# A layer step with RWKV and GLA mixing and a feed-forward block

A Trainium2 kernel in Tile, and a series of changes to it. Each change is traced through the code, then its result is given.

The kernel runs 1024 prompt tokens in two halves of 512, with 32 sample tokens (eight sequences of four) joined to the first half. Projections split fp32 operands into F32R high and low parts and accumulate three matmuls per K tile in PSUM. Python generators wrapped as threads interleave the emission of projections, the RWKV chains of eight `Pair` objects and the GLA work; named events and the modelled tensor time `pe.t` decide whose code comes next. For the mixing, PSUM is divided into two banks each for the tags `g` and `t` and one each for `r`, `s`, `o` and `og`. Tile supplies the semaphores and slots that order the engines.

## The inputs

The reference program's inputs, by name, type and shape:

~~~text
x_prompt: float32 [1, 1024, 1024]
x_sample: float32 [8, 4, 1024]
state_rwkv: float32 [1, 8, 8, 64, 64]
state_shift: float32 [1, 8, 1, 1792]
state_gla: float32 [1, 8, 4, 64, 128]
state_conv: float32 [1, 8, 2, 2816]
w_in: float32 [1, 1024, 3344]
tok_mu: float32 [1, 1792]
w0: float32 [1, 512]
w_lora_up: float32 [1, 64, 512]
a0: float32 [1, 512]
a_lora_up: float32 [1, 64, 512]
g_lora_up: float32 [1, 128, 512]
k_k: float32 [1, 512]
k_a: float32 [1, 512]
r_k: float32 [1, 8, 64]
lnx_g: float32 [1, 512]
lnx_b: float32 [1, 512]
vres_bias: float32 [0, 512]
vres_down: float32 [0, 512, 32]
vres_up: float32 [0, 32, 512]
gla_f_up: float32 [1, 16, 256]
gla_f_bias: float32 [1, 256]
gla_norm_g: float32 [1, 128]
w_out: float32 [1, 1024, 1024]
ln1_g: float32 [1, 1024]
ln1_b: float32 [1, 1024]
w_up: float32 [1, 1024, 5632]
conv_w: float32 [1, 3, 2816]
conv_b: float32 [1, 2816]
w_down: float32 [1, 2816, 1024]
ln2_g: float32 [1, 1024]
ln2_b: float32 [1, 1024]
~~~

## The kernel

This version passes the check below. Parts that the changes do not touch are left out, as marked.

~~~python
import math
from contextlib import ExitStack
import concourse.bass as bass
import concourse.tile as tile
from concourse import mybir
from concourse.masks import make_identity
from concourse._compat import with_exitstack
F32 = mybir.dt.float32
F32R = mybir.dt.float32r
I32 = mybir.dt.int32
AF = mybir.ActivationFunctionType
ALU = mybir.AluOpType
AX = mybir.AxisListType
PSUM = bass.MemoryType.PSUM
P = 128
D = 1024
KT = 8
NP = 1024
NB = 8
NS = 4
NSAM = NB * NS
NT = NP + NSAM
NSHIFT = 14
DFF = 2816
NF = DFF // P
CH = 64
ALPHA = 2.0 ** 0.25
LN_EPS = 1e-5
GN_EPS = 64e-5
RMS_EPS = 1e-5
DEC = math.exp(-0.5)
HALVES = ((0, 544, ((0, 272), (272, 544))), (512, 512, ((0, 512),)))
V_MU, V_W0, V_A0, V_KK, V_KA, V_RK, V_LG, V_LB, V_FB, V_NG = (
    0, 14, 18, 22, 26, 30, 34, 38, 42, 44)
NV = 45
# ... lines 36 to 44 left out
):
# ... lines 46 to 49 left out
        def count(self, k, m, n, passes):
            mode = tuple(next(r for r in (32, 64, P) if x <= r) for x in (k, m))
            share = max(0.25, mode[0] * mode[1] / (P * P) * (2 if mode == (64, 64) else 1))
            load = m / 1200.0
            if mode != self.mode:
                self.t += 0.1 + load
                self.mode = mode
            self.t += passes * max(share * n / 2400.0 * passes, share * load, 0.013)
        def matmul(self, out, lhsT, rhs, **kw):
            self.count(lhsT.shape[0], math.prod(lhsT.shape[1:]), math.prod(rhs.shape[1:]),
                       2 if rhs.dtype == F32 else 1)
            return nc.tensor.matmul(out, lhsT, rhs, **kw)
        def transpose(self, out, in_, idn):
            self.count(P, P, 2 * in_.shape[0], 1)
            return nc.tensor.transpose(out, in_, idn)
    pe = TensorE()
    cp = ctx.enter_context(tc.tile_pool(name="cp", bufs=1))
    right = ExitStack()
    p1 = right.enter_context(tc.tile_pool(name="p1", bufs=1, side="right"))
    def rtok(t0):
        return x_prompt[0, t0:t0 + P, :] if t0 < NP else x_sample.rearrange("b t d -> (b t) d")
    def ytok(t0):
        return y_p[0, t0:t0 + P, :] if t0 < NP else y_s.rearrange("b t d -> (b t) d")
    def f(ap):
        return ap.bitcast(F32)
    ident = cp.tile([P, P], F32, name="ident")
    make_identity(nc, ident)
    mask = p1.tile([P, P], F32, name="mask")
    rep32 = p1.tile([P, 68 + NB], F32, name="rep32")
    smask, seqp, mhalf, mrow = rep32[:, 0:64], rep32[:, 64:72], rep32[:, 72:74], rep32[:, 74:76]
    seqf = p1.tile([P, NB, NB, NS], F32, name="seqf")
    ones2 = p1.tile([P, P], F32, name="ones2")
    cmat = p1.tile([P, P], F32, name="cmat")
    sel2 = p1.tile([P, 2], F32, name="sel2")
    smk = p1.tile([P, 544], mybir.dt.bfloat16, name="smk")
    eps = cp.tile([P, 3], F32, name="eps")
# ... lines 86 to 89 left out
    vec = p1.tile([P, NV], F32, name="vec")
    omu = p1.tile([P, NSHIFT], F32, name="omu")
    oka = p1.tile([P, 4], F32, name="oka")
    hwa = p1.tile([P, 8], F32, name="hwa")
    hng = p1.tile([P, 1], F32, name="hng")
    sst = p1.tile([P, NSHIFT, NB], F32, name="sst")
    nsh = p1.tile([P, NSHIFT, 9], F32, name="nsh")
    halo = p1.tile([P, NSHIFT], F32, name="halo")
    def col(j):
        return vec[:, j:j + 1]
    L1, L2, POST, PY, GY, IY, SLOT = 0.6, 0.4, 7.0, 2.0, 0.9, 1.0, 1.4
    R_PRIO = (0, 2, 2, 1, 4.0, 5, 6, 7)
    G_PRIO = (-4.0, 0.5, 7.5, 9.0)
    drp = ctx.enter_context(tc.tile_pool(name="drp", bufs=1, space=bass.MemoryType.DRAM))
    od = [drp.tile([P, KT, 512], F32, name=f"od{i}") for i in range(2)]
    obs = cp.tile([P, KT, NSAM], F32, name="obs")
    sbon = p1.tile([P, 4, NSAM], F32, name="sbon")
    cx = ExitStack()
    psx = ExitStack()
    p2 = cx.enter_context(tc.tile_pool(name="p2", bufs=1))
    px = cx.enter_context(tc.tile_pool(name="px", bufs=1))
    pg = ctx.enter_context(tc.tile_pool(name="pg", bufs=2, space=PSUM))
    pt = ctx.enter_context(tc.tile_pool(name="pt", bufs=2, space=PSUM))
    pr = psx.enter_context(tc.tile_pool(name="pr", bufs=1, space=PSUM))
    pss = psx.enter_context(tc.tile_pool(name="pss", bufs=1, space=PSUM))
    po = psx.enter_context(tc.tile_pool(name="po", bufs=1, space=PSUM))
    events = set()
    class Thread:
        def __init__(self, gen):
            self.gen, self.due, self.blocked, self.alive, self.free, self.prio = gen, 0.0, None, True, True, 0.0
            self.pe = True
        def ready(self):
            if self.blocked == "lock":
                return "lock" not in events
            if self.blocked in events or isinstance(self.blocked, float) and self.blocked <= pe.t:
                self.blocked = None
            return self.alive and self.blocked is None
        def step(self):
# ... lines 128 to 138 left out
            elif item[0] == "done":
                events.add(item[1])
            elif item[0] in ("wait", "until"):
                self.blocked = item[1]
                self.free = True
# ... lines 144 to 174 left out
    def s1(shape, name, i):
        return rr_.tile(shape, F32, name=name, tag=f"s{i}")
    def win_load(c0, k0, m=P):
        raw = px.tile([P, 4, m], F32, name="wraw", tag="wraw", bufs=3)
        sp.dma_start(raw, w_in[0, 128 * k0:128 * k0 + 512, c0:c0 + m].rearrange("(k p) c -> p k c", p=P))
        return raw
    def win_tile(c0, m=P, raws=(None, None)):
        out = []
        for raw, k0 in zip(raws, (0, 4)):
            raw = raw or win_load(c0, k0, m)
            wh = px.tile([P, 4, m], F32R, name="wh", tag="wh", bufs=4)
            act.copy(wh, raw)
            wl = px.tile([P, 4, m], F32R, name="wl", tag="wl", bufs=4)
            pool.tensor_tensor(wl, raw, f(wh), ALU.subtract)
            out += [(wh[:, j, :], wl[:, j, :]) for j in range(4)]
        return out
    def gemm(ps, ws, s, e, m=P):
        for k in range(KT):
            wh, wl = ws[k]
            o = ps[:m, 0:e - s]
            pe.matmul(o, wh, xh[:, k, s:e], start=k == 0, stop=False)
            yield 0
            pe.matmul(o, wh, xl[:, k, s:e], start=False, stop=False)
            yield 0
            pe.matmul(o, wl, xh[:, k, s:e], start=False, stop=k == KT - 1)
            yield 0
    def gtile():
        return pg.tile([P, 512], F32, name="g", tag="g")
    def otile(tag="o"):
        return po.tile([P, 512], F32, name="ops" + tag, tag=tag)
    def ttile():
        return pt.tile([P, 512], F32, name="t", tag="t")
    def s3(ap):
        return ap.rearrange("p (b t) -> p b t", t=NS)
    def c3(ap):
        return ap[:, 0:512].rearrange("p (c t) -> p c t", t=CH)
    def rsqrt_ln(out, src, bias, scale):
        act.activation(out, src, AF.Ln, bias=bias, scale=scale)
        act.activation(out, out, AF.Exp, scale=-0.5)
    def rows_rsqrt(cols, n, v0, v1, op0, op1):
        ps = ttile()
        for j in range((n + P - 1) // P):
            w = min(P, n - P * j)
            for sq, sel, c in cols:
                m = sel.shape[1]
                pe.matmul(ps[0:w, 2 * j + c:2 * j + c + m], sq[:, P * j:P * j + w], sel, start=True, stop=True)
        st = p1.tile([P, 3, 10], F32, name="rst", tag="rst", bufs=2)
# ... lines 222 to 231 left out
        return y
    def pair_rsqrt(sq, n, *ops):
        y = rows_rsqrt([(sq, sel2, 0)], n, *ops)
        act.copy(sq[:, 0:512].rearrange("p (a c) -> p a c", c=64), y[:, 0:8].unsqueeze(2).to_broadcast([P, 8, 64]))
        return y
    def pair_spread(ye):
        ps = ttile()
        for j in range(4):
            pe.transpose(ps[:, j * P:(j + 1) * P], ye[:, j * P:(j + 1) * P], ident)
        return ps
    class Pair:
        def __init__(self, i):
            self.i, self.p, self.H = i, i % 4, Hs[i // 4]
    def rwkv_inverse(Q):
        E = Q.E
        dl = rr_.tile([P, 16, 32], F32, name="dl", tag="iA")
# ... lines 248 to 253 left out
        l1 = rr_.tile([P, 16, 32], F32, name="l1", tag="iB")
        dve.transpose(l1.rearrange("p a b -> p (a b)"), dl.rearrange("p a b -> p (a b)"))
        mlo, mhi = mhalf[:, 0:1], mhalf[:, 1:2]
        lt = rr_.tile([P, 512], F32, name="lt", tag="iC")
# ... lines 258 to 261 left out
        tm = rr_.tile([P, 256], F32, name="tm", tag="iD")[:, 0:225].rearrange("p (a b) -> p a b", a=15)
# ... lines 263 to 270 left out
        z = rr_.tile([P, 16, 32], F32, name="z", tag="iA")
# ... lines 272 to 274 left out
        tx = rr_.tile([P, 16, 32], F32, name="tx", tag="iB")
        dve.transpose(tx.rearrange("p a b -> p (a b)"), z.rearrange("p a b -> p (a b)"))
        t16 = rr_.tile([P, 8, 32], F32, name="t16", tag="iD")
        act.copy(t16.rearrange("p c (b t) -> p c b t", b=2),
                 tx[:, :, 0:16].rearrange("p t (b c) -> p c b t", b=2))
        z = rr_.tile([P, 16, 32], F32, name="z2", tag="iA")
        dve.tensor_scalar_mul(z[:, :, 0:16], ttr, mlo)
        dve.tensor_scalar_mul(z[:, :, 16:32], ttr, mhi)
        xx = rr_.tile([P, 16, 32], F32, name="xx", tag="iB")
        dve.transpose(xx.rearrange("p a b -> p (a b)"), z.rearrange("p a b -> p (a b)"))
        x32 = rr_.tile([P, 8, 32], F32, name="x32", tag="iE")
        act.copy(x32.rearrange("p c (b t) -> p c b t", b=2),
                 xx[:, :, 0:16].rearrange("p t (b c) -> p c b t", b=2))
        ty = rr_.tile([P, 2, 8, 32], F32, name="ty", tag="iA")
# ... lines 289 to 346 left out
    def rwkv_values(Q):
        E, UV, bkT = Q.E, Q.UV, Q.bkT
        Q.RU = rr_.tile([P, 8, 64], F32, name="RU", tag="RU")
        Q.YS = rr_.tile([P, 8, 64], F32, name="YS", tag="YS")
# ... lines 351 to 365 left out
    def rwkv_chunks(Q):
        E, UV, bkT, ar, pcs, RU, YS = Q.E, Q.UV, Q.bkT, Q.ar, Q.pcs, Q.RU, Q.YS
        osb = Q.osb = p1.tile([P, 512], F32, name="osb", tag="gosb")
        Ss = [srw[Q.p]] + [YS[:, c, :] for c in range(8)]
        def spread(j):
            for h in range(2):
                pool.tensor_copy(az[j % 2][own[h], :, oth[h]], ar[own[h], 2 * j:2 * j + 2, 0, :])
# ... lines 373 to 375 left out
        for c in range(8):
            S = Ss[c]
            pS = rr_.tile([P, 64], F32, name="pS", tag="pS")
            pool.tensor_tensor(pS, S, pcs[:, c:c + 1].to_broadcast([P, 64]), ALU.mult)
            pool.tensor_tensor(pS, pS, YS[:, c, :], ALU.add)
            rp = pr.tile([P, 512], F32, name="rp", tag="r")
# ... lines 382 to 384 left out
            Rt = rr_.tile([P, 64], F32, name="Rt", tag="Rt")
            dve.tensor_tensor(Rt, rp[:, 0:64], RU[:, c, :], ALU.add)
            yield ("off", L1)
            up = pr.tile([P, 512], F32, name="up", tag="r")
# ... lines 389 to 391 left out
            sps = pss.tile([P, 512], F32, name="sps", tag="s")
# ... lines 393 to 410 left out
    def rwkv_tail(Q):
        p, on = Q.p, Q.osb
        sq = p1.tile([P, 512], F32, name="sqo", tag="sqo")
        yield 1.0
        oc = ttile()
        pe.matmul(oc, cmat, on, start=True, stop=True)
        act.activation(sq, oc, AF.Square)
        act.copy(on, oc)
        yield 1.5
        pair_rsqrt(sq, 512, 1.0 / 64, GN_EPS, ALU.mult, ALU.add)
        yield 4.0
        rs = pair_spread(sq)
        dve.scalar_tensor_tensor(on, on, col(V_LG + p), rs, ALU.mult, ALU.mult)
        dve.scalar_tensor_tensor(on, on, col(V_LB + p), Q.bon, ALU.add, ALU.add)
# ... lines 425 to 430 left out
    def rwkv_samples(g):
        nat = [pl.tile([P, 4, P], F32, name=f"nat{a}", tag=f"qa{a}") for a in range(2)]
        s0t = pl.tile([P, 2, NB, 64], F32, name="s0t", tag="SV0")
        ue = pl.tile([P, 2, NB, 64], F32, name="ue", tag="SV1")
        ax = pl.tile([P, 2, NB, NSAM], F32, name="ax", tag="kt")
        small = pl.tile([P, 4, 2, 64], F32, name="small", tag="gos2", bufs=2)
        Es, suv, sbt, Rs = [small[:, i] for i in range(4)]
        us = pl.tile([P, 2, 2, 64], F32, name="us", tag="gos2", bufs=2)
        Us = [us[:, 0], us[:, 1]]
# ... lines 440 to 445 left out
        for a in range(2):
            ps = ttile()
            for b in range(4):
                pe.transpose(ps[:, b * P:(b + 1) * P], nat[a][:, b, :], ident)
            act.copy(s0t[:, a].rearrange("p b v -> p (b v)"), ps)
            dve.tensor_tensor(ax[:, a], sar[:, 2 * g + a, 0:1, :].to_broadcast([P, NB, NSAM]),
                              seqf.rearrange("p a b t -> p a (b t)"), ALU.mult)
        ps = ttile()
        for a in range(2):
            p = 2 * g + a
            for h in range(2):
                r = slice(64 * h, 64 * h + 64)
                pe.matmul(ps[r, 64 * a:64 * a + 64], sbk[r, p].rearrange("p a b -> p (a b)"),
                          sar[r, p].rearrange("p a b -> p (a b)"), start=True, stop=True,
                          tile_position=(64 * h, 64 * h))
        dve.tensor_tensor(Es, ps[:, 0:128].rearrange("p (a t) -> p a t", a=2),
                          smask.unsqueeze(1).to_broadcast([P, 2, 64]), ALU.mult)
        yield 1.0
        ps = ttile()
        for a in range(2):
            p = 2 * g + a
            pe.transpose(ps[0:32, a * P:(a + 1) * P], sv[:, p, :], ident)
            pe.transpose(ps[0:64, (2 + a) * P:(3 + a) * P], sbk[:, p].rearrange("p a b -> p (a b)"), ident)
        psv = ps.rearrange("p (i a c) -> p i a c", i=2, a=2)
        for h in range(2):
            hs = slice(64 * h, 64 * h + 64)
            act.copy(suv[64 * h + 32:64 * h + 64], psv[0:32, 0, :, hs])
            act.copy(sbt[hs], psv[0:64, 1, :, hs])
        yield 1.5
        rp = pr.tile([P, 512], F32, name="rp", tag="r")
        for a in range(2):
            for h in range(2):
                r = slice(64 * h, 64 * h + 64)
                o = slice(64 * h, 64 * h + 32)
                kr = slice(64 * h + 32, 64 * h + 64)
                for b in range(NB):
                    pe.matmul(rp[o, 64 * a:64 * a + 64], ax[r, a, b, :], s0t[r, a, b, :], start=b == 0, stop=False,
                              tile_position=(64 * h, 64 * h))
                pe.matmul(rp[o, 64 * a:64 * a + 64], Es[kr, a, 0:32], suv[kr, a, :], start=False, stop=True,
                          tile_position=(64 * h + 32, 64 * h))
        rpv = rp[:, 0:128].rearrange("p (a v) -> p a v", a=2)
        for h in range(2):
            o = slice(64 * h, 64 * h + 32)
            act.copy(Rs[o], rpv[o])
        yield 1.0
        cur = Rs
        for it in range(3):
            up = pr.tile([P, 512], F32, name="up", tag="r")
            upv = up[:, 0:128].rearrange("p (a v) -> p a v", a=2)
            nx = suv if it == 2 else Us[it]
            for h in range(2):
                o = slice(64 * h, 64 * h + 32)
                for a in range(2):
                    pe.matmul(up[o, 64 * a:64 * a + 64], Es[o, a, 0:32], cur[o, a, :], start=True, stop=True,
                              tile_position=(64 * h, 64 * h))
                dve.tensor_tensor(nx[o], Rs[o], upv[o], ALU.add)
            cur = nx
            yield 1.0
        ops = otile("og")
        for a in range(2):
            p = 2 * g + a
            for h in range(2):
                r = slice(64 * h, 64 * h + 64)
                for b in range(NB):
                    pe.matmul(ops[r, 32 * a + NS * b:32 * a + NS * b + NS], s0t[r, a, b, :],
                              sar[r, p, 1, NS * b:NS * b + NS], start=b == 0, stop=False,
                              tile_position=(64 * h, 64 * h), skip_group_check=True)
                pe.matmul(ops[r, 32 * a:32 * a + 32], suv[r, a, :], Es[r, a, 32:64], start=False, stop=True,
                          tile_position=(64 * h, 64 * h), skip_group_check=True)
            dve.tensor_tensor(ue[:, a], suv[:, a:a + 1, :].to_broadcast([P, NB, 64]),
                              seqp.unsqueeze(2).to_broadcast([P, NB, 64]), ALU.mult)
        ons = pl.tile([P, 4, NSAM * 2], F32, name="ons", tag="kT")
        osb, sq, on = ons[:, 0], ons[:, 1], ons[:, 2]
        act.copy(osb, ops[:, 0:64])
        yield 1.0
        oc = ttile()
        pe.matmul(oc[:, 0:64], cmat, osb, start=True, stop=True)
        act.activation(sq, oc[:, 0:64], AF.Square)
        act.copy(osb, oc[:, 0:64])
        for a in range(2):
            p = 2 * g + a
            sps = pss.tile([P, 512], F32, name="sps", tag="s")
            for h in range(2):
                r = slice(64 * h, 64 * h + 64)
                pe.matmul(sps[r, :], sbt[r, a, :], ue[r, a].rearrange("p a b -> p (a b)"), start=True, stop=True,
                          tile_position=(64 * h, 64 * h))
            dve.tensor_tensor(s0t[:, a], s0t[:, a], sps.rearrange("p (b v) -> p b v", b=NB), ALU.add)
            pool.tensor_tensor(s0t[:, a], s0t[:, a], spc[:, p, :].unsqueeze(2).to_broadcast([P, NB, 64]), ALU.mult)
        yield 1.0
        vp = ttile()
# ... lines 536 to 559 left out
    def gla_chain(gp, hf, st):
        qa, ep, kT, S, n, blocks = st["qa"], st["ep"], st["kT"], st["S"], st["n"], st["blocks"]
        osb = [pl.tile([P, 544], F32, name="gosb", tag="gos2", bufs=2) for h in range(2)]
        for c in range(8):
            if c % 4 == 0:
                ops = otile("og")
            pS = pl.tile([P, P], F32, name="gpS", tag="gpS", bufs=2)
            sps = pss.tile([P, 512], F32, name="gsps", tag="s")
# ... lines 568 to 586 left out
        sqs = [pl.tile([P, 544], F32, name="gsq", tag=f"qa{h}") for h in range(2)]
# ... lines 588 to 593 left out
        for h in range(2):
            t = osb[h]
            for s in range(0, n, 512):
                e = min(s + 512, n)
                rs = ttile()
                for r in range(s, e, P):
                    w, c = min(P, n - r), r // P * 2 + h
                    pe.transpose(rs[:, r - s:r - s + w], y[0:w, c:c + 1].to_broadcast([w, P]), ident[0:w, 0:w])
                dve.scalar_tensor_tensor(t[:, s:e], t[:, s:e], hng, rs[:, 0:e - s], ALU.mult, ALU.mult)
            pool.tensor_tensor(t[:, 0:n], t[:, 0:n], st["sg"][h][:, 0:n], ALU.mult)
# ... lines 604 to 607 left out
    def gla_samples(gp, st, osb):
        qa, ep, kT, S, kt_ = st["qa"], st["ep"], st["kT"], st["S"], st["kt"]
        s0 = st["s0"]
        ps = ttile()
        As = pl.tile([P, 32], F32, name="As", tag="As")
        for h in range(2):
            r = slice(64 * h, 64 * h + 64)
            o = slice(64 - 64 * h, 96 - 64 * h)
            pe.matmul(ps[o, 0:32], kt_[r, 512:544], qa[h][r, 512:544], start=True, stop=True,
                      tile_position=(64 * h, 64 - 64 * h))
            dve.tensor_tensor(As[o, :], ps[o, 0:32], smask[o, 32:64], ALU.mult)
        yield 1.0
        for h in range(2):
            r = slice(64 * h, 64 * h + 64)
            o = slice(64 - 64 * h, 96 - 64 * h)
            ops = otile("og")
            for b in range(NB):
                pe.matmul(ops[:, NS * b:NS * b + NS], s0[b // 4][r, b % 4, :],
                          qa[h][r, 512 + NS * b:512 + NS * b + NS], start=b == 0, stop=False,
                          tile_position=(64 * h, 0), skip_group_check=True)
            pe.matmul(ops[:, 0:32], S[h][o, 8, :], As[o, :], start=False, stop=True,
                      tile_position=(64 - 64 * h, 0), skip_group_check=True)
            act.copy(osb[h][:, 512:544], ops[:, 0:32])
        yield 1.0
        pcb = s3(ep[:, 512:544])[:, :, NS - 1]
        for j in range(2):
            ve = pl.tile([P, 4, P], F32, name="ve", tag="vb")
            sps = pss.tile([P, 512], F32, name="gsps", tag="s")
            for h in range(2):
                r = slice(64 * h, 64 * h + 64)
                o = slice(64 - 64 * h, 96 - 64 * h)
                dve.tensor_tensor(ve[o], S[h][o, 8:9, :].to_broadcast([32, 4, P]),
                                  seqp[o, 4 * j:4 * j + 4].unsqueeze(2).to_broadcast([32, 4, P]), ALU.mult)
                pe.matmul(sps[r, :], kT[o, 8, :], ve[o].rearrange("p a b -> p (a b)"),
                          start=True, stop=True, tile_position=(64 - 64 * h, 64 * h))
            sb = s0[j]
            dve.tensor_tensor(sb, sb, sps.rearrange("p (b v) -> p b v", b=4), ALU.add)
            pool.tensor_tensor(sb, sb, pcb[:, 4 * j:4 * j + 4].unsqueeze(2).to_broadcast([P, 4, P]), ALU.mult)
            for h in range(2):
                sp.dma_start(gla_s[0, 4 * j:4 * j + 4, 2 * gp + h].rearrange("b k v -> k b v"),
                             sb[64 * h:64 * h + 64])
            yield 1.0
    xh = px.tile([P, KT, 544], F32R, name="xh")
    xl = px.tile([P, KT, 544], F32R, name="xl")
    class Half:
        pass
    def shifted(H, c0, xs, ws=None):
        ft = c0 // P
        ws = ws or win_tile(c0)
        mu, halo_ = col(V_MU + ft), halo[:, ft:ft + 1]
        def add_prev(out, prev):
            dve.scalar_tensor_tensor(out, prev, mu, out, ALU.mult, ALU.add)
        for s, e in H.blocks:
            ps = gtile()
            yield from gemm(ps, ws, s, e)
            ep = min(e, 512)
            m = ep - s
            act.activation(xs[:, s:e], ps[:, 0:e - s], AF.Identity, scale=omu[:, ft:ft + 1])
            add_prev(xs[:, s + 1:ep], ps[:, 0:m - 1])
            add_prev(xs[:, s:s + 1], halo_)
            dve.tensor_copy(halo_ if H.base + ep < NP else nsh[:, ft, 0:1], ps[:, m - 1:m])
            if e > 512:
                pv, xv = s3(ps[:, 512 - s:544 - s]), s3(xs[:, 512:544])
                add_prev(xv[:, :, 1:], pv[:, :, 0:NS - 1])
                add_prev(xv[:, :, 0], sst[:, ft, :])
                dve.tensor_copy(nsh[:, ft, 1:9], pv[:, :, NS - 1])
    def small_mm(H, terms, fn):
        for s, e in H.blocks:
            ps = gtile()
            for i, (lhsT, rhs) in enumerate(terms):
                pe.matmul(ps[:, 0:e - s], lhsT, rhs[:, s:e], start=i == 0, stop=i == len(terms) - 1)
            fn(ps[:, 0:e - s], s, e)
            yield (e - s) / 600.0
    def load_x(H, between=None):
        tiles = []
        for g in range(2):
            for t0 in range(0, H.n, P):
                w, i = min(P, H.n - t0), len(tiles)
                if H.sam:
                    xt = (px.tile([P, 512], F32, name="xt", tag=("wh", "wl")[i // 4], bufs=4) if i < 8 else
                          p2.tile([P, 512], F32, name="xt", tag=("e1", "e3")[i - 8]))
                else:
                    tag, bufs = (("wraw", 3), ("wh", 4), ("wl", 4))[i % 3]
                    xt = px.tile([P, 512], F32, name="xt", tag=tag, bufs=bufs)
                sp.dma_start(xt[:w, :], rtok(H.base + t0 if t0 < 512 else NP)[:, 512 * g:512 * g + 512])
                tiles.append((t0, w, g, xt))
            if between:
                between(4 * g)
        yield ("until", pe.t + 3.0)
        for i, (t0, w, g, xt) in enumerate(tiles):
            if i % 2 == 0 or i > 3 and not H.sam:
                ps = ttile()
            else:
                ps = gtile() if i < 4 else otile("og" if i % 4 == 1 else "o")
            for j in range(4):
                pe.transpose(ps[:, j * P:j * P + w], xt[:w, j * P:(j + 1) * P], ident[:w, :w])
            src = ps.rearrange("p (j t) -> p j t", j=4)[:, :, :w]
            act.copy(xh[:, 4 * g:4 * g + 4, t0:t0 + w], src)
            dve.tensor_tensor(xl[:, 4 * g:4 * g + 4, t0:t0 + w], src,
                              f(xh[:, 4 * g:4 * g + 4, t0:t0 + w]), ALU.subtract)
            yield 0.5
    def half_start(H, ws=(None, None)):
# ... lines 710 to 712 left out
        lx = p2.tile([P, 544], F32, name="lx", tag="e4")
        yield from shifted(H, 1536, lx, ws[0])
        act.activation(lx[0:64, 0:n], lx[0:64, 0:n], AF.Tanh)
        for i, t in enumerate((lws, las)):
            r, q = slice(64 * i, 64 * i + 64), slice(64 - 64 * i, 128 - 64 * i)
            act.copy(t[r, 0:n], lx[r, 0:n])
            dve.tensor_tensor(t[q, 0:n], lx[r, 0:n], f(t[r, 0:n]), ALU.subtract)
        H.gx = gx = p1.tile([P, 544], F32, name="gx", tag="gx", bufs=2)
        yield from shifted(H, 1664, gx, ws[1])
        act.activation(gx[:, 0:n], gx[:, 0:n], AF.Tanh, scale=0.5)
        dve.tensor_scalar(gx[:, 0:n], gx[:, 0:n], 0.5, 0.5, ALU.mult, ALU.add)
        if H.sam:
            pool.tensor_copy(gxs, gx[:, 512:544])
    def rwkv_prep(Q):
        H, p = Q.H, Q.p
        n, sam = H.n, H.sam
        pcs = Q.pcs = rr_.tile([P, 8], F32, name="pcs", tag="pcs", bufs=3)
        pc0 = p * P
        cs = slice(pc0, pc0 + P)
        sw = p2.tile([P, 544], F32, name="sw", tag="e1")
        aa = s1([P, 544], "aa", 0)
        yield from small_mm(H, [(lww[:, cs], lws), (lwl[0:64, cs], lws[0:64])], lambda ps, s, e: act.activation(
            sw[:, s:e], ps, AF.Tanh, bias=hwa[:, p:p + 1], scale=0.5))
        yield from small_mm(H, [(lwa[:, cs], las), (lwl[64:128, cs], las[64:128])], lambda ps, s, e: act.activation(
            aa[:, s:e], ps, AF.Tanh, bias=hwa[:, 4 + p:5 + p], scale=0.5))
        dve.tensor_scalar(sw[:, 0:n], sw[:, 0:n], 0.5, 0.5, ALU.mult, ALU.add)
        dve.tensor_scalar(aa[:, 0:n], aa[:, 0:n], 0.5, 0.5, ALU.mult, ALU.add)
        k2 = s1([P, 544], "k2", 4)
        act.activation(k2[:, 0:n], aa[:, 0:n], AF.Identity, scale=col(V_KA + p), bias=oka[:, p:p + 1])
        cum = p2.tile([P, 544], F32, name="cum", tag="e3")
        dve.tensor_tensor_scan(cum[:, 0:n], smk[:, 0:n], sw[:, 0:n], 0.0, ALU.mult, ALU.add)
        pp = s1([P, 8, CH + 1], "pp", 1)
        pool.memset(pp[:, :, 0:1], 1.0)
        act.activation(pp[:, :, 1:], cum[:, 0:512].rearrange("p (c t) -> p c t", t=CH), AF.Exp, scale=-DEC)
        pool.tensor_copy(pcs, pp[:, :, CH])
        if sam:
            pps = rr_.tile([P, NB, NS + 1], F32, name="pps", tag="pps")
            pool.memset(pps[:, :, 0:1], 1.0)
            act.activation(pps[:, :, 1:], s3(cum[:, 512:544]), AF.Exp, scale=-DEC)
            pool.tensor_copy(spc[:, p, :], pps[:, :, NS])
        pin = cum
        act.activation(pin[:, 0:n], cum[:, 0:n], AF.Exp, scale=DEC)
        k = s1([P, 544], "k", 2)
        yield from shifted(H, 512 + pc0, k)
        if Q.i:
            yield ("wait", f"P{Q.i - 1}")
        sq = p2.tile([P, 544], F32, name="sq", tag="e1")
        act.activation(sq[:, 0:n], k[:, 0:n], AF.Square, scale=col(V_KK + p))
        rr = s1([P, 544], "r", 3)
        yield from shifted(H, pc0, rr)
        y = pair_rsqrt(sq, n, 1e-24, 0.0, ALU.max, ALU.add)
        if Q.i >= 2:
            yield ("wait", f"C{Q.i - 2}")
        Q.E = rr_.tile([P, 8, 2, 2, CH], F32, name="E", tag="E", bufs=2)
        Q.UV = rr_.tile([P, 8, P], F32, name="UV", tag="UV", bufs=2)
        Q.bkT = rr_.tile([P, 8, P], F32, name="bkT", tag="bkT", bufs=2)
        Q.ar = rr_.tile([P, 8, 2, CH], F32, name="ar", tag="ar", bufs=2)
        Q.bon = rr_.tile([P, 512], F32, name="bon", tag="bon", bufs=2)
        kk = p2.tile([P, 544], F32, name="kk", tag="e4")
        dve.scalar_tensor_tensor(kk[:, 0:512], k[:, 0:512], col(V_KK + p), pair_spread(sq), ALU.mult, ALU.mult)
        if sam:
            ps = ttile()
# ... lines 775 to 779 left out
        bk = rr_.tile([P, 8, 2, CH], F32, name="bk", tag="bk")
        ba = p2.tile([P, 544], F32, name="ba", tag="e1")
# ... lines 782 to 799 left out
        v = p2.tile([P, 544], F32, name="v", tag="e4")
# ... lines 801 to 827 left out
        def bonus(ps, s, e):
            m = min(e, 512)
            dve.tensor_tensor(Q.bon[:, s:m], ps[:, 0:m - s], v[:, s:m], ALU.mult)
            if e > 512:
                dve.tensor_tensor(sbon[:, p, :], ps[:, 512 - s:544 - s], v[:, 512:544], ALU.mult)
# ... lines 833 to 843 left out
    def gla_f(H):
        ws = []
        for k0 in (0, 4):
            raw = px.tile([P, 4, 16], F32, name="fraw", tag="wraw", bufs=3)
            sp.dma_start(raw, w_in[0, 128 * k0:128 * k0 + 512, 3328:3344].rearrange("(k p) c -> p k c", p=P))
            t = px.tile([P, 4, 32], F32R, name="fwh", tag="wh", bufs=4)
# ... lines 850 to 852 left out
        H.fl = fl = p2.tile([32, 544], F32, name="fl", tag="fl")
# ... lines 854 to 860 left out
    def gla_prep(H, gp, st):
# ... lines 862 to 864 left out
        e1 = p2.tile([P, 544], F32, name="ge1", tag="e1")
        e2 = pl.tile([P, 544], F32, name="ge2", tag="e2")
        def dec(ps, s, e):
            dve.tensor_scalar(e1[:, s:e], ps, col(V_FB + gp), 0.0, ALU.add, ALU.min)
            act.activation(e2[:, s:e], ps, AF.Abs, bias=col(V_FB + gp))
# ... lines 870 to 873 left out
        cum = p2.tile([P, 544], F32, name="gcum", tag="e3")
        dve.tensor_tensor_scan(cum[:, 0:n], smk[:, 0:n], e1[:, 0:n], 0.0, ALU.mult, ALU.add)
        ep = pl.tile([P, 544], F32, name="gep", tag="gep")
# ... lines 877 to 879 left out
        qa = [pl.tile([P, 544], F32, name=f"qa{h}", tag=f"qa{h}") for h in range(2)]
        kt_ = pl.tile([P, 544], F32, name="kt_", tag="kt")
# ... lines 882 to 896 left out
        kT = pl.tile([P, 9, CH], F32, name="kT", tag="kT")
        S = [pl.tile([P, 9, P], F32, name=f"SV{h}", tag=f"SV{h}") for h in range(2)]
        for h in range(2):
# ... lines 900 to 903 left out
            vb = pl.tile([P, 544], F32, name="vb", tag="vb")
# ... lines 905 to 943 left out
        if sam:
            s0 = [pl.tile([P, 4, P], F32, name=f"gs0{j}", tag=("e2", "e5")[j]) for j in range(2)]
# ... lines 946 to 952 left out
        for h in range(2):
            t = pl.tile([P, 544], F32, name="sg", tag="sg", bufs=2)
# ... lines 955 to 964 left out
    def seq(*gens):
        for it in gens:
            yield from it
# ... lines 968 to 1005 left out
    def small_loads():
        with tc.tile_pool(name="p0", bufs=1, side="right") as p0:
            vr = p0.tile([NV, P], F32, name="vr")
# ... lines 1009 to 1029 left out
            sr = p0.tile([NB, NSHIFT * P], F32, name="sr")
# ... lines 1031 to 1036 left out
    for hf, (base, n, blocks) in enumerate(HALVES):
        H = Half()
# ... lines 1039 to 1047 left out
    rr_ = right.enter_context(tc.tile_pool(name="rr_", bufs=1, side="right"))
    pls = ExitStack()
    pl = pls.enter_context(tc.tile_pool(name="pl", bufs=1, side="right"))
    pool.memset(halo, 0.0)
    ws0.append(win_tile(1664))
    lww, lwa, lwl = [p2.tile([P, 512], F32R, name=f"lw{i}") for i in range(3)]
    lws, las = [p2.tile([P, 544], F32R, name=f"ls{i}") for i in range(2)]
    for i, (t, src) in enumerate(((lww, w_lora_up), (lwa, a_lora_up))):
        raw = p2.tile([P, 512], F32, name="lraw", tag=("e1", "e3")[i])
# ... lines 1057 to 1061 left out
    gw = p1.tile([P, 512], F32, name="gw")
    sp.dma_start(gw, g_lora_up[0])
    fw = p2.tile([32, 256], F32, name="fw")
    for i in range(2):
        sp.dma_start(fw[16 * i:16 * i + 16, :], gla_f_up[0])
    srw = [rr_.tile([P, 64], F32, name=f"srw{p}", tag=f"S{p}") for p in range(4)]
    az = [rr_.tile([P, 2, P], F32, name=f"az{j}") for j in range(2)]
    for t in az:
        pool.memset(t, 0.0)
    sgl = [p1.tile([P, P], F32, name=f"sgl{p}") for p in range(2)]
    for t in srw + sgl:
        pool.memset(t, 0.0)
    gxs = p1.tile([P, NSAM], F32, name="gxs")
    sar = p1.tile([P, 4, 2, NSAM], F32, name="sar")
    sbk = p1.tile([P, 4, 2, NSAM], F32, name="sbk")
    sv = p1.tile([P, 4, NSAM], F32, name="sv")
    spc = p1.tile([P, 4, NB], F32, name="spc")
    Qs = [Pair(i) for i in range(8)]
    def chain_c():
        for Q in Qs:
            yield ("wait", f"P{Q.i}")
            yield 1.0
            rwkv_values(Q)
            yield ("wait", f"I{Q.i}")
            if Q.i >= 2:
                yield ("wait", f"T{Q.i - 2}")
            yield ("off", 1.0)
            yield from rwkv_chunks(Q)
            yield ("done", f"C{Q.i}")
    def chain_p():
        for Q in Qs:
            yield ("wait", f"R{Q.i}")
            if Q.i >= 2:
                yield ("wait", f"T{Q.i - 2}")
            yield max(0.0, Q.t + POST - pe.t)
            yield from Q.post
            yield ("done", f"P{Q.i}")
    def chain_i():
        for Q in Qs:
            yield ("wait", f"P{Q.i}")
            yield 3.0
            yield from rwkv_inverse(Q)
            yield ("done", f"I{Q.i}")
    def chain_t():
        for Q in Qs:
            yield ("wait", f"C{Q.i}")
            yield from rwkv_tail(Q)
            yield ("done", f"T{Q.i}")
# ... lines 1110 to 1164 left out
    def delay_posts(stream):
        pend, t0 = [], 0.0
        for item in stream:
            if isinstance(item, tuple) and item[0] == "post":
# ... lines 1169 to 1171 left out
                continue
            wait = isinstance(item, tuple) and item[0] == "wait" and item[1] not in events
            if pend and wait and pe.t - t0 < POST:
                yield ("until", t0 + POST)
# ... lines 1176 to 1182 left out
    def state_out():
        for g in range(2):
# ... lines 1185 to 1187 left out
            so = rr_.tile([64, 256], F32, name="so", tag="iA")
# ... lines 1189 to 1193 left out
    def shift_out():
        for g in range(4):
            m = min(4, NSHIFT - 4 * g)
            ps = ttile()
            for j in range(m):
                pe.transpose(ps[0:9, j * P:(j + 1) * P], nsh[:, 4 * g + j, :], ident)
            so = rr_.tile([9, 512], F32, name="sho", tag=f"s{g}")
            act.copy(so[:, 0:m * P], ps[0:9, 0:m * P])
            sp.dma_start(shift_p[0, 0, :, 512 * g:512 * g + m * P], so[0:1, 0:m * P])
            sp.dma_start(shift_s[0, :, 0, 512 * g:512 * g + m * P], so[1:9, 0:m * P])
# ... lines 1204 to 1207 left out
    def fetch_wout():
        e = [rr_.tile([P, 2, D], F32, name="woe", tag="E", bufs=2) for _ in range(2)]
# ... lines 1210 to 1214 left out
        W.raw = [e[0][:, 1, :]] + [
            rr_.tile([P, D], F32, name="woraw", tag=tag, bufs=n)
# ... lines 1217 to 1223 left out
    def load_wout():
        W.f0 = ctx.enter_context(tc.tile_pool(name="f0", bufs=1))
        W.x0 = W.f0.tile([P, D], F32, name="x0", tag="whu")
        sp.dma_start(W.x0, rtok(0))
        W.qw = q = wop.enter_context(tc.tile_pool(name="wo", bufs=1))
        W.wos = [(q.tile([P, D], F32R, name=f"woh{k}"), q.tile([P, D], F32R, name=f"wol{k}")) for k in range(KT)]
# ... lines 1230 to 1235 left out
    def open_x1():
# ... lines 1237 to 1240 left out
        W.q = wop.enter_context(tc.tile_pool(name="q", bufs=1))
        x1r = ctx.enter_context(tc.tile_pool(name="x1r", bufs=1, side="right"))
        xap = xas.enter_context(tc.tile_pool(name="xap", bufs=1, side="right"))
        W.ya = [x1r.tile([P, 4, D], F32, name="ya0"), x1r.tile([P, T0 // P - 4, D], F32, name="ya1")]
        W.xb = [x1r.tile([P, KT, 544], F32R, name=f"xb{i}") for i in range(2)]
        W.yc = x1r.tile([P, KT, NT - T0], F32, name="yc")
        W.cvec = x1r.tile([P, 4, NF], F32, name="cvec")
        W.sct = x1r.tile([P, NF, 16], F32, name="sct")
        W.xa = [xap.tile([P, KT, 512], F32R, name=f"xa{i}") for i in range(2)]
    def load_ln1():
        q = W.q
        W.g1b = []
        for nm, src in (("g1b", ln1_g), ("b1b", ln1_b)):
            t = q.tile([P, D], F32, name=nm)
            sp.dma_start(t, src[0].partition_broadcast(P))
            W.g1b.append(t)
    def load_obs(t0):
        if t0 == NP:
            return obs
        pl_, tag = ((W.f0, "whu"), (W.qw, "ob"), (W.f0, "wraw"))[t0 // P % 3]
        t = pl_.tile([P, KT, P], F32, name="ob", tag=tag)
        sp.dma_start(t, od[t0 // 512][:, :, t0 % 512:t0 % 512 + P])
        return t
    def conv_consts():
        cr = W.q.tile([4 * NF, P], F32, name="cr", tag="xz", bufs=4)
# ... lines 1266 to 1271 left out
        for n0 in range(0, NF, 8):
            m = min(8, NF - n0)
            scr = W.q.tile([16, D], F32, name="scr", tag="xz", bufs=4)
# ... lines 1275 to 1278 left out
    def wload(src, pl_, tag, cols):
        raw = pl_.tile([P, D], F32, name="wraw", tag="wraw")
        sp.dma_start(raw.rearrange("p (k c) -> p k c", k=KT) if cols else raw, src)
        wh = pl_.tile([P, D], F32R, name="wh" + tag, tag="wh" + tag)
        act.copy(wh, raw)
        return raw, wh
    def wrest(raw, wh, tag, cols):
        wl = W.q2.tile([P, D], F32R, name="wl" + tag, tag="wl" + tag)
        dve.tensor_tensor(wl, raw, f(wh), ALU.subtract)
        if cols:
            return wh.rearrange("p (k c) -> p k c", k=KT), wl.rearrange("p (k c) -> p k c", k=KT)
        return wh, wl
    def up_cols(c0):
        return w_up[0, :, c0:c0 + P].rearrange("(k p) c -> p k c", p=P)
    def first_up():
        raw = W.q.tile([P, D], F32, name="w0raw", tag="xz", bufs=4)
        sp.dma_start(raw.rearrange("p (k c) -> p k c", k=KT), up_cols(0))
        wh = W.f0.tile([P, D], F32R, name="w0h", tag="whu")
        act.copy(wh, raw)
        wl = W.f0.tile([P, D], F32R, name="w0l", tag="wraw")
        dve.tensor_tensor(wl, raw, f(wh), ALU.subtract)
        W.first = [t.rearrange("p (k c) -> p k c", k=KT) for t in (wh, wl)]
    def wup(c0):
        return wrest(*wload(up_cols(c0), W.q2, "u", True), "u", True)
    def wdn(i, pl_=None, tag="u"):
        return wrest(*wload(w_down[0, i * P:(i + 1) * P, :], pl_ or W.q2, tag, False), tag, False)
    def stats(q, halves, w):
        st = q.tile([P, 2, 6], F32, name="st", tag="st", bufs=2)
        mv = q.tile([P, 2], F32, name="mv", tag="mv", bufs=2)
        for j in range(2):
            dve.bn_stats(st[:w, j, :], halves[j])
        dve.bn_aggr(mv[:w, :], st[:w].rearrange("p a b -> p (a b)"))
        act.activation(mv[:w, 1:2], mv[:w, 1:2], AF.Sqrt, bias=e_ln[:w])
        dve.reciprocal(mv[:w, 1:2], mv[:w, 1:2])
        return mv
    def wout(t0):
        w = min(P, NT - t0)
        def out_tile():
            if t0 < T0:
                return W.ya[t0 // 512][:, t0 % 512 // P, :]
            return W.q.tile([P, D], F32, name="xz", tag="xz", bufs=4)
# ... lines 1320 to 1325 left out
        for i, k0 in enumerate((4, 6, 0, 2)):
            if t0:
                src = ob[:, k0:k0 + 2, :]
                oh = W.q.tile([P, 2, P], F32R, name="oh", tag="oh", bufs=3)
                act.copy(oh[:, :, :w], src[:, :, :w])
                ol = W.q.tile([P, 2, P], F32R, name="ol", tag="ol", bufs=2)
# ... lines 1332 to 1382 left out
    with ExitStack() as c3_:
        q1 = c3_.enter_context(tc.tile_pool(name="f1", bufs=1))
        W.q2 = q2 = c3_.enter_context(tc.tile_pool(name="f2", bufs=2))
        pdn = c3_.enter_context(tc.tile_pool(name="pdn", bufs=4, space=PSUM))
        ncv = q1.tile([P, NF, 18], F32, name="ncv")
        def up_gemm(ps, wh, wl, s, e):
            x1, o = (xa, 0) if s < 512 else (xb, 512)
            for k in range(KT):
                h_, l_ = x1[0][:, k, s - o:e - o], x1[1][:, k, s - o:e - o]
                pe.matmul(ps[:, 0:e - s], wh[:, k, :], h_, start=k == 0, stop=False)
                pe.matmul(ps[:, 0:e - s], wh[:, k, :], l_, start=False, stop=False)
                pe.matmul(ps[:, 0:e - s], wl[:, k, :], h_, start=False, stop=k == KT - 1)
        turn = [0]
        def ustile():
            turn[0] += 1
            return gtile() if turn[0] % 4 in (1, 2) else ttile()
        def upproj(i):
            gwh, gwl = wup(i * P) if i else W.first
            gp = q1.tile([P, 1080], F32, name="gp", tag="gp")
# ... lines 1402 to 1415 left out
            ac = q1.tile([P, 1072], F32, name="ac", tag="ac")
# ... lines 1417 to 1422 left out
            hh = q2.tile([P, NT], F32R, name="hh", tag="hh", bufs=4)
            hl = q2.tile([P, NT], F32R, name="hl", tag="hl", bufs=4)
            for s, e in fb:
# ... lines 1426 to 1431 left out
                if e > NP:
                    sv_ = q2.tile([P, NB, NS], F32, name="svv", tag="svv")
# ... lines 1434 to 1438 left out
        def down_tok(ws, hs, t, first):
            y = W.ya[t // 4][:, t % 4, :]
            ts_ = slice(t * P, (t + 1) * P)
            for hn in range(2):
                cs = slice(512 * hn, 512 * hn + 512)
                ps = pdn.tile([P, 512], F32, name="dn", tag="dn")
# ... lines 1445 to 1454 left out
        def down_ch(ws, hs, m):
            ms = slice(m * P, (m + 1) * P)
            ps = pdn.tile([P, 512], F32, name="dn", tag="dn")
# ... lines 1458 to 1466 left out
        def norm_out(t0, w, halves, last=False):
            mv = stats(q2, halves, w)
            yt = q3.tile([P, D], F32, name="yt", tag="yt", bufs=3)
            for g in range(2):
# ... lines 1471 to 1475 left out
                else:
                    nb = q2.tile([P, 1], F32, name="nb", tag="nb")
# ... lines 1478 to 1485 left out
        def conv_out(g):
            m = min(4, NF - 4 * g)
            ps = pdn.tile([P, 512], F32, name="dn", tag="dn")
            for j in range(m):
                pe.transpose(ps[0:18, j * P:(j + 1) * P], ncv[:, 4 * g + j, :], ident)
            so = q1.tile([18, 512], F32, name="cvo", tag="cvo")
            act.copy(so[:, 0:m * P], ps[0:18, 0:m * P])
            sp.dma_start(conv_p[0, 0, :, 512 * g:512 * g + m * P], so[0:2, 0:m * P])
            sp.dma_start(conv_s[0].rearrange("b j c -> (b j) c")[:, 512 * g:512 * g + m * P], so[2:18, 0:m * P])
        NG = NF // 2 - 2
# ... lines 1496 to 1511 left out
        q3 = c3_.enter_context(tc.tile_pool(name="f3", bufs=2, side="right"))
        for nm, src in (("g2", ln2_g), ("b2", ln2_b)):
            t = q3.tile([P, D], F32, name=nm, tag=nm, bufs=1)
# ... lines 1515 to 1534 left out
_INS = ['x_prompt', 'x_sample', 'state_rwkv', 'state_shift', 'state_gla', 'state_conv',
# ... lines 1536 to 1538 left out
_OUTS = [(1, 1024, 1024), (8, 4, 1024), (1, 1, 8, 64, 64), (1, 8, 8, 64, 64), (1, 1, 1, 1792),
         (1, 8, 1, 1792), (1, 1, 4, 64, 128), (1, 8, 4, 64, 128), (1, 1, 2, 2816), (1, 8, 2, 2816)]
def kernel(**inputs):
    import numpy as _np
    import concourse.bacc as _bacc
    import concourse.tile as _tile
    from concourse.bass_utils import run_bass_kernel_spmd as _run
    nc = _bacc.Bacc("TRN2", target_bir_lowering=False, num_devices=1)
    arrays, args = {}, []
    for name in _INS:
        a = _np.ascontiguousarray(inputs[name])
        arrays[f"in_{name}_dram"] = a
        args.append(nc.dram_tensor(f"in_{name}_dram", a.shape, mybir.dt.from_np(a.dtype), kind="ExternalInput").ap())
    for i, shape in enumerate(_OUTS):
        args.append(nc.dram_tensor(f"out_{i}_dram", shape, F32, kind="ExternalOutput").ap())
    with _tile.TileContext(nc) as tc:
# ... lines 1555 to 1558 left out
~~~

## The check

Each version is built for the chip and then run in the instruction-level simulator with its race detector on. The run must end, and the outputs must be finite and agree with the reference within bounds. A version can fail by a data race (a PSUM bank conflict among them), a semaphore race, a deadlock, NaN or inf, wrong values, a read of memory that it has not written, or a refusal by the build. The simulator fills memory that was never written with NaN and refuses most reads of bytes that still belong to an earlier tile. Tile gives a tile its slot at its first write; tiles of one tag take their slots in the order in which the code first writes them, while other ready work may be reordered; a deadlock over slots is found when the kernel is built.

## Change 1, to the kernel above

~~~diff
--- before.py
+++ after.py
@@ -617,17 +617,32 @@
                       tile_position=(64 * h, 64 - 64 * h))
             dve.tensor_tensor(As[o, :], ps[o, 0:32], smask[o, 32:64], ALU.mult)
         yield 1.0
-        for h in range(2):
-            r = slice(64 * h, 64 * h + 64)
+        qx = [pl.tile([P, 4, NSAM], F32, name="qx", tag="gpS", bufs=2) for j in range(2)]
+        for j in range(2):
+            for h in range(2):
+                r = slice(64 * h, 64 * h + 64)
+                dve.tensor_tensor(qx[j][r], qa[h][r, 512:544].unsqueeze(1).to_broadcast([64, 4, NSAM]),
+                                  seqf[r, 4 * j:4 * j + 4].rearrange("p a b t -> p a (b t)"), ALU.mult)
+        ops = otile("og")
+        for b in range(NB):
+            for h in range(2):
+                r = slice(64 * h, 64 * h + 64)
+                pe.matmul(ops[64 * h:64 * h + 32, 0:P], qx[b // 4][r, b % 4, :], s0[b // 4][r, b % 4, :],
+                          start=b == 0, stop=False, tile_position=(64 * h, 64 * h), skip_group_check=True)
+        for h in range(2):
             o = slice(64 - 64 * h, 96 - 64 * h)
-            ops = otile("og")
-            for b in range(NB):
-                pe.matmul(ops[:, NS * b:NS * b + NS], s0[b // 4][r, b % 4, :],
-                          qa[h][r, 512 + NS * b:512 + NS * b + NS], start=b == 0, stop=False,
-                          tile_position=(64 * h, 0), skip_group_check=True)
-            pe.matmul(ops[:, 0:32], S[h][o, 8, :], As[o, :], start=False, stop=True,
-                      tile_position=(64 - 64 * h, 0), skip_group_check=True)
-            act.copy(osb[h][:, 512:544], ops[:, 0:32])
+            pe.matmul(ops[64 * h:64 * h + 32, 0:P], As[o, :], S[h][o, 8, :], start=False, stop=True,
+                      tile_position=(64 - 64 * h, 64 * h), skip_group_check=True)
+        ogs = pl.tile([P, P], F32, name="ogs", tag="gpS", bufs=2)
+        for h in range(2):
+            o = slice(64 * h, 64 * h + 32)
+            act.copy(ogs[o], ops[o, 0:P])
+        yield 1.0
+        for h in range(2):
+            o = slice(64 * h, 64 * h + 32)
+            ps = ttile()
+            pe.matmul(ps[:, 0:32], ogs[o, :], ident[o, o], start=True, stop=True, tile_position=(64 * h, 0))
+            act.copy(osb[h][:, 512:544], ps[:, 0:32])
         yield 1.0
         pcb = s3(ep[:, 512:544])[:, :, NS - 1]
         for j in range(2):
~~~

The change computes the sample outputs of `gla_samples` with tokens on partitions, using masked queries `qx`, and turns them back through `ogs` and `ident`. Two things are to be checked: whether the matmuls into `ops` accumulate each head's full sum in its own 32 partitions, and whether `qx` and `ogs` can obtain the two `gpS` slots at their first writes.

Head `h` has its queries and states on partitions 64h to 64h+63, and `qx` keeps, for sequence b, only that sequence's four tokens, with the `seqf` that also masks `ax`. A head's eight matmuls add [32, 128] products into `ops[64 * h:64 * h + 32, 0:P]`. `start=b == 0` occurs once per head. The Trainium skill's page "PSUM — Partial Sum Buffer" says it clears bits only on the quadrants written, here partitions 0-31 or 64-95, so neither head clears the other. The `As` matmuls then add onto set bits. In both tile shapes, 64x32 and 32x32, the two row tiles write different quadrants. `ogs` against `ident` restores channels by tokens, each head in its own `t` tile, so `osb` receives the same sums.

`qx[0]` and `qx[1]` fill both `gpS` slots. `ogs` is first written by copies of `ops`, which follow all sixteen matmuls that read `qx`. Those matmuls need `s0`, `qx` and the `og` bank, and nothing from `ogs`. A `gpS` slot therefore frees first, and no circle forms.

Verdict: it passes the check.

Result: the version passed the check.

## Change 2, on top of change 1

~~~diff
--- before.py
+++ after.py
@@ -217,7 +217,9 @@
             w = min(P, n - P * j)
             for sq, sel, c in cols:
                 m = sel.shape[1]
-                pe.matmul(ps[0:w, 2 * j + c:2 * j + c + m], sq[:, P * j:P * j + w], sel, start=True, stop=True)
+                pe.matmul(ps[0:w, 32 * (2 * j + c):32 * (2 * j + c + m)], sq[:, P * j:P * j + w],
+                          sel.unsqueeze(2).to_broadcast([P, m, 32]), start=True, stop=True)
+        ps = ps.rearrange("p (x r) -> p x r", r=32)[:, :, 0]
         st = p1.tile([P, 3, 10], F32, name="rst", tag="rst", bufs=2)
         a, y, t = [st[:, i, 0:10 if n > 512 else 8] for i in range(3)]
         if n > 512:
@@ -432,7 +434,7 @@
         nat = [pl.tile([P, 4, P], F32, name=f"nat{a}", tag=f"qa{a}") for a in range(2)]
         s0t = pl.tile([P, 2, NB, 64], F32, name="s0t", tag="SV0")
         ue = pl.tile([P, 2, NB, 64], F32, name="ue", tag="SV1")
-        ax = pl.tile([P, 2, NB, NSAM], F32, name="ax", tag="kt")
+        ax = [pl.tile([P, NB, 2, NSAM], F32, name=f"ax{a}", tag=("kt", "vb")[a]) for a in range(2)]
         small = pl.tile([P, 4, 2, 64], F32, name="small", tag="gos2", bufs=2)
         Es, suv, sbt, Rs = [small[:, i] for i in range(4)]
         us = pl.tile([P, 2, 2, 64], F32, name="us", tag="gos2", bufs=2)
@@ -448,8 +450,9 @@
             for b in range(4):
                 pe.transpose(ps[:, b * P:(b + 1) * P], nat[a][:, b, :], ident)
             act.copy(s0t[:, a].rearrange("p b v -> p (b v)"), ps)
-            dve.tensor_tensor(ax[:, a], sar[:, 2 * g + a, 0:1, :].to_broadcast([P, NB, NSAM]),
-                              seqf.rearrange("p a b t -> p a (b t)"), ALU.mult)
+            dve.tensor_tensor(ax[a], sar[:, 2 * g + a].unsqueeze(1).to_broadcast([P, NB, 2, NSAM]),
+                              seqf.rearrange("p a b t -> p a (b t)").unsqueeze(2).to_broadcast([P, NB, 2, NSAM]),
+                              ALU.mult)
         ps = ttile()
         for a in range(2):
             p = 2 * g + a
@@ -472,21 +475,24 @@
             act.copy(suv[64 * h + 32:64 * h + 64], psv[0:32, 0, :, hs])
             act.copy(sbt[hs], psv[0:64, 1, :, hs])
         yield 1.5
-        rp = pr.tile([P, 512], F32, name="rp", tag="r")
+        ops = otile("og")
         for a in range(2):
+            cs = slice(64 * a, 64 * a + 64)
             for h in range(2):
                 r = slice(64 * h, 64 * h + 64)
-                o = slice(64 * h, 64 * h + 32)
+                for b in range(NB):
+                    pe.matmul(ops[r, cs], ax[a][r, b].rearrange("p i t -> p (i t)"), s0t[r, a, b, :],
+                              start=a + b == 0, stop=False, tile_position=(64 * h, 64 * h), skip_group_check=True)
+                    if b == 3:
+                        yield 0.0
+            for h in range(2):
                 kr = slice(64 * h + 32, 64 * h + 64)
-                for b in range(NB):
-                    pe.matmul(rp[o, 64 * a:64 * a + 64], ax[r, a, b, :], s0t[r, a, b, :], start=b == 0, stop=False,
-                              tile_position=(64 * h, 64 * h))
-                pe.matmul(rp[o, 64 * a:64 * a + 64], Es[kr, a, 0:32], suv[kr, a, :], start=False, stop=True,
-                          tile_position=(64 * h + 32, 64 * h))
-        rpv = rp[:, 0:128].rearrange("p (a v) -> p a v", a=2)
+                pe.matmul(ops[64 * h:64 * h + 32, cs], Es[kr, a, 0:32], suv[kr, a, :], start=False, stop=True,
+                          tile_position=(64 * h + 32, 64 * h), skip_group_check=True)
+            yield 0.0
         for h in range(2):
             o = slice(64 * h, 64 * h + 32)
-            act.copy(Rs[o], rpv[o])
+            act.copy(Rs[o], ops[o, 0:128].rearrange("p (a v) -> p a v", a=2))
         yield 1.0
         cur = Rs
         for it in range(3):
@@ -693,6 +699,9 @@
                 pe.matmul(ps[:, 0:e - s], lhsT, rhs[:, s:e], start=i == 0, stop=i == len(terms) - 1)
             fn(ps[:, 0:e - s], s, e)
             yield (e - s) / 600.0
+    def take(gen, n):
+        for _, item in zip(range(n), gen):
+            yield item
     def load_x(H, between=None):
         tiles = []
         for g in range(2):
@@ -746,10 +755,15 @@
         cs = slice(pc0, pc0 + P)
         sw = p2.tile([P, 544], F32, name="sw", tag="e1")
         aa = s1([P, 544], "aa", 0)
-        yield from small_mm(H, [(lww[:, cs], lws), (lwl[0:64, cs], lws[0:64])], lambda ps, s, e: act.activation(
-            sw[:, s:e], ps, AF.Tanh, bias=hwa[:, p:p + 1], scale=0.5))
-        yield from small_mm(H, [(lwa[:, cs], las), (lwl[64:128, cs], las[64:128])], lambda ps, s, e: act.activation(
-            aa[:, s:e], ps, AF.Tanh, bias=hwa[:, 4 + p:5 + p], scale=0.5))
+        k = s1([P, 544], "k", 2)
+        main = shifted(H, 512 + pc0, k)
+        yield from take(main, 9)
+        for out, lw, ls, lo, bias in ((sw, lww, lws, slice(0, 64), hwa[:, p:p + 1]),
+                                      (aa, lwa, las, slice(64, 128), hwa[:, 4 + p:5 + p])):
+            for item in small_mm(H, [(lw[:, cs], ls), (lwl[lo, cs], ls[lo])], lambda ps, s, e: act.activation(
+                    out[:, s:e], ps, AF.Tanh, bias=bias, scale=0.5)):
+                yield item
+                yield from take(main, 9)
         dve.tensor_scalar(sw[:, 0:n], sw[:, 0:n], 0.5, 0.5, ALU.mult, ALU.add)
         dve.tensor_scalar(aa[:, 0:n], aa[:, 0:n], 0.5, 0.5, ALU.mult, ALU.add)
         k2 = s1([P, 544], "k2", 4)
@@ -767,8 +781,7 @@
             pool.tensor_copy(spc[:, p, :], pps[:, :, NS])
         pin = cum
         act.activation(pin[:, 0:n], cum[:, 0:n], AF.Exp, scale=DEC)
-        k = s1([P, 544], "k", 2)
-        yield from shifted(H, 512 + pc0, k)
+        yield from main
         if Q.i:
             yield ("wait", f"P{Q.i - 1}")
         sq = p2.tile([P, 544], F32, name="sq", tag="e1")
~~~

The change widens `rows_rsqrt` products, merges the state products of `rwkv_samples` into one `og` tile, and interleaves `k`'s projection with `small_mm`. Two things are to be checked: whether `start=a + b == 0` leaves both column ranges of `ops` correctly begun and summed, and whether `take` runs `main` completely and in order within the slots of `g` and `s2`.

For each `h`, only the matmul with a = b = 0 has `start=True`. It writes 64 partitions, so it clears the bank's bits on that head's two quadrants across all columns and sets columns 0-63. At a = 1 the b = 0 matmul finds clear bits in columns 64-127 and overwrites; the next seven add, and the `Es` matmuls add to the lower 32 rows. Other threads may emit at the yields, but `og` has one slot and `ops` keeps it until the copies into `Rs`, which read only those finished rows.

`zip(range(n), gen)` asks the range first, so `take` drops no item. `gemm` yields 24 items per block: of half 0's 48, the takes run 9 + 4 × 9 = 45 and `yield from main` the rest; half 1's 24 end inside the third take. `small_mm` writes and reads its `g` tile without a yield between, so `main`'s open tile and one more fit two slots. `k` is one `s2` tile, still written ahead of the wait for `P{Q.i - 1}`.

In `rows_rsqrt` at most 320 of 512 columns are used, and `[:, :, 0]` restores index 2j + c.

Verdict: it passes the check.

Result: the version passed the check.

## Change 3, on top of change 1

~~~diff
--- before.py
+++ after.py
@@ -638,11 +638,13 @@
             o = slice(64 * h, 64 * h + 32)
             act.copy(ogs[o], ops[o, 0:P])
         yield 1.0
+        ps = ttile()
         for h in range(2):
             o = slice(64 * h, 64 * h + 32)
-            ps = ttile()
-            pe.matmul(ps[:, 0:32], ogs[o, :], ident[o, o], start=True, stop=True, tile_position=(64 * h, 0))
-            act.copy(osb[h][:, 512:544], ps[:, 0:32])
+            pe.matmul(ps[:, 32 * h:32 * h + 32], ogs[o, :], ident[o, o], start=True, stop=True,
+                      tile_position=(64 * h, 0))
+        for h in range(2):
+            act.copy(osb[h][:, 512:544], ps[:, 32 * h:32 * h + 32])
         yield 1.0
         pcb = s3(ep[:, 512:544])[:, :, NS - 1]
         for j in range(2):
~~~

The change puts both heads' transposed outputs in `gla_samples` into adjacent columns of one `ps` tile and copies them out after both matmuls. Two things are to be checked: whether the matmuls at row positions 0 and 64 may write the same bank and partitions of `ps`, and whether head 0's columns keep their values across the second `start=True` until `act.copy` reads them.

Both matmuls have a 32-row, 128-column stationary operand, `ogs[o, :]`, at partitions 0 and 64, with `tile_position=(64 * h, 0)`. They are therefore two row tiles of one 32x128 tiling mode. Their outputs, `ps[:, 0:32]` and `ps[:, 32:64]`, lie in one [128, 512] fp32 tile, which is one 2 KiB bank, and each covers partitions 0-127.

What each matmul waits for is the `act.copy` that wrote its half of `ogs`. No instruction of another engine stands between the two, so only the tensor queue's order relates them. The Trainium skill's page "TensorE: Matmul & The Clock Gate" shows that matmuls on different row groups overlap, starting about 4 ns apart. Both then write all four quadrants of the same bank at once; with 32 columns each this is a collision on the chip as well.

The columns themselves are disjoint and each matmul is a whole group. The second `start=True` would clear bits, not head 0's data, before the copies. That place holds, but the unordered writes into `ps` are a race.

Verdict: it fails with a data race.

Result: the version failed with a data race.

~~~text
PsumBankConflict: PSUM bank conflict (core 0): PE WRITE(t_1770) and the earlier PE WRITE(t_1770) both use PSUM bank 2, partitions 0-31, and nothing orders them: the earlier instruction is PE instruction #902 and engine PE is only synchronized with PE instructions through #842. PSUM collision: two Tensor Engine matmuls from different row tiles (stationary operands at SBUF partitions 0 and 64, tiling mode 32x128) write the same PSUM bank quadrant (partitions 0-127 and 0-127) without ordering. The PE array runs different row tiles of one tiling mode concurrently; on trn2 this is NRT error 1004 (PSUM_COLLISION) at 4 or more fp32 columns per matmul and silently wrong sums at 1-2 columns. Order the two with a semaphore wait, or put them on different banks. (neuron-cc's scheduler fences such pairs, in a pass concourse does not run; Tile serializes the accesses to each PSUM bank.)
[cut]
~~~

## Change 4, on top of change 2

~~~diff
--- before.py
+++ after.py
@@ -507,19 +507,22 @@
                 dve.tensor_tensor(nx[o], Rs[o], upv[o], ALU.add)
             cur = nx
             yield 1.0
+        for a in range(2):
+            for h in range(2):
+                r = slice(64 * h, 64 * h + 64)
+                pe.matmul(ops[64 * h + 32:64 * h + 64, 64 * a:64 * a + 64], Es[r, a, 32:64], suv[r, a, :],
+                          start=False, stop=True, tile_position=(64 * h, 64 * h + 32), skip_group_check=True)
+            dve.tensor_tensor(ue[:, a], suv[:, a:a + 1, :].to_broadcast([P, NB, 64]),
+                              seqp.unsqueeze(2).to_broadcast([P, NB, 64]), ALU.mult)
+        ost = pl.tile([P, P], F32, name="ost", tag="gpS", bufs=2)
+        act.copy(ost, ops[:, 0:128])
+        yield 1.0
         ops = otile("og")
         for a in range(2):
-            p = 2 * g + a
-            for h in range(2):
-                r = slice(64 * h, 64 * h + 64)
-                for b in range(NB):
-                    pe.matmul(ops[r, 32 * a + NS * b:32 * a + NS * b + NS], s0t[r, a, b, :],
-                              sar[r, p, 1, NS * b:NS * b + NS], start=b == 0, stop=False,
-                              tile_position=(64 * h, 64 * h), skip_group_check=True)
-                pe.matmul(ops[r, 32 * a:32 * a + 32], suv[r, a, :], Es[r, a, 32:64], start=False, stop=True,
-                          tile_position=(64 * h, 64 * h), skip_group_check=True)
-            dve.tensor_tensor(ue[:, a], suv[:, a:a + 1, :].to_broadcast([P, NB, 64]),
-                              seqp.unsqueeze(2).to_broadcast([P, NB, 64]), ALU.mult)
+            for h in range(2):
+                o = slice(64 * h + 32, 64 * h + 64)
+                pe.matmul(ops[64 * h:64 * h + 64, 32 * a:32 * a + 32], ost[o, 64 * a:64 * a + 64], ident[o, o],
+                          start=True, stop=True, tile_position=(64 * h + 32, 64 * h))
         ons = pl.tile([P, 4, NSAM * 2], F32, name="ons", tag="kT")
         osb, sq, on = ons[:, 0], ons[:, 1], ons[:, 2]
         act.copy(osb, ops[:, 0:64])
@@ -644,11 +647,13 @@
             o = slice(64 * h, 64 * h + 32)
             act.copy(ogs[o], ops[o, 0:P])
         yield 1.0
+        ps = ttile()
         for h in range(2):
             o = slice(64 * h, 64 * h + 32)
-            ps = ttile()
-            pe.matmul(ps[:, 0:32], ogs[o, :], ident[o, o], start=True, stop=True, tile_position=(64 * h, 0))
-            act.copy(osb[h][:, 512:544], ps[:, 0:32])
+            pe.matmul(ps[:, 32 * h:32 * h + 32], ogs[o, :], ident[o, o], start=True, stop=True,
+                      tile_position=(64 * h, 0))
+        for h in range(2):
+            act.copy(osb[h][:, 512:544], ps[:, 32 * h:32 * h + 32])
         yield 1.0
         pcb = s3(ep[:, 512:544])[:, :, NS - 1]
         for j in range(2):
~~~

The change finishes the `rwkv_samples` outputs in the earlier `ops` and turns them through `ost`, and puts both heads' transposes in `gla_samples` into one `ps`. Two things are to be checked: whether the upper rows of `ops` keep their sums and slot until `ost` is copied, and whether the matmuls at row positions 0 and 64 may write the same bank and partitions of `ps`.

In `rwkv_samples` the first `ops` keeps the single `og` slot until `act.copy(ost, ops[:, 0:128])`. Its one start per head covers both of that head's quadrants, and the later matmuls into the lower rows leave quadrants 1 and 3 alone. The added `Es` matmuls therefore extend the open sums. The turning matmuls at rows 32 and 96 write partitions 0-63 and 64-127, so they share no quadrant.

In `gla_samples` the two matmuls read `ogs` at partitions 0 and 64, each with 32 rows and 128 columns, at `tile_position=(64 * h, 0)`. They write `ps[:, 0:32]` and `ps[:, 32:64]`: the same 2 KiB bank, partitions 0-127 both times. Each waits for the copy that filled its part of `ogs`; nothing makes the second wait for the first.

The Trainium skill's page "PSUM — Partial Sum Buffer" states that two row tiles of one tiling mode writing one bank and quadrant collide, raising an error from four fp32 columns upward. Here each writes 32 columns. Disjoint columns do not separate them, so the second write to `ps` races the first, on a chip too.

Verdict: it fails with a data race.

Result: the version failed with a data race.

~~~text
PsumBankConflict: PSUM bank conflict (core 0): PE WRITE(t_1761) and the earlier PE WRITE(t_1761) both use PSUM bank 2, partitions 0-31, and nothing orders them: the earlier instruction is PE instruction #908 and engine PE is only synchronized with PE instructions through #848. PSUM collision: two Tensor Engine matmuls from different row tiles (stationary operands at SBUF partitions 0 and 64, tiling mode 32x128) write the same PSUM bank quadrant (partitions 0-127 and 0-127) without ordering. The PE array runs different row tiles of one tiling mode concurrently; on trn2 this is NRT error 1004 (PSUM_COLLISION) at 4 or more fp32 columns per matmul and silently wrong sums at 1-2 columns. Order the two with a semaphore wait, or put them on different banks. (neuron-cc's scheduler fences such pairs, in a pass concourse does not run; Tile serializes the accesses to each PSUM bank.)
[cut]
~~~
